# Decoder block step: adaptive norms, pooling, convolution, spatial gating, feed-forward

A Trainium2 kernel in Tile, and a series of changes to it. Each change is traced through the code, then its result is given.

The kernel traces a static list `items` through `drive`, which loads weight tiles ahead within nine `raw` slots, splits each piece two items ahead into a high and a low part, and then issues its matmuls. Each `Piece` multiplies 256 rows of a weight matrix by split activations in three products per contraction tile, summing into four PSUM banks that the whole group shares; the last piece of a group calls `done`. `Ada` items compute the modulation rows `mod` in a `psB` bank and write them to SBUF in a `finish` hook a few items later. VectorE and ScalarE evacuate the banks; together with GpSimd they build norms, branches and residuals, and DMAs store the outputs. Dependencies follow the code's order of reads and writes, and pool slots are reused once every access to a tile is over.

## The inputs

The reference program's inputs, by name, type and shape:

~~~text
x_prompt: float32 [1, 256, 2048]
x_sample: float32 [8, 4, 2048]
state_pool: float32 [1, 8, 15, 512]
state_conv: float32 [1, 8, 2, 1024]
c_prompt: float32 [1, 2048]
c_sample: float32 [8, 2048]
norm1: float32 [1, 2048]
norm2: float32 [1, 2048]
w_ada: float32 [1, 2048, 12288]
b_ada: float32 [1, 12288]
w_in: float32 [1, 2048, 10752]
w_pool_grp: float32 [1, 4, 128, 128]
pool_scale: float32 [1, 512]
w_conv: float32 [1, 3, 1024]
sgu_norm: float32 [1, 512]
w_sgu: float32 [1, 4, 128, 128]
b_sgu: float32 [1, 4, 128]
w_br_pool: float32 [1, 512, 2048]
w_br_conv: float32 [1, 1024, 2048]
w_br_sgu: float32 [1, 512, 2048]
w_out: float32 [1, 2048, 2048]
w_ff1: float32 [1, 2048, 8192]
w_ff2: float32 [1, 8192, 2048]
final_norm: float32 [2048]
~~~

## The kernel

This version passes the check below.

~~~python
from contextlib import ExitStack
import concourse.bass as bass
import concourse.tile as tile
from concourse import mybir
from concourse.masks import make_identity
from concourse._compat import with_exitstack
F32 = mybir.dt.float32
F32R = mybir.dt.float32r
AF = mybir.ActivationFunctionType
ALU = mybir.AluOpType
AX = mybir.AxisListType
P = 128
D = 2048
KT = D // P
TP = 256
NS = 8
TS = 4
T = TP + NS * TS
NSEQ = NS + 1
TU = T + NSEQ + 1
EPS = 1e-6
OFF_P, OFF_XC, OFF_BC, OFF_CC, OFF_U, OFF_V, OFF_G = 0, 512, 1536, 2560, 3584, 4096, 4608
SQRT_2_PI = 0.7978845608028654
RAW = 9
LOOK_SPLIT = 3
@with_exitstack
def decoder_step(ctx: ExitStack, tc: tile.TileContext, A: dict, O: dict):
    nc = tc.nc
    V, S, G, PE = nc.vector, nc.scalar, nc.gpsimd, nc.tensor
    const = ctx.enter_context(tc.tile_pool(name="const", bufs=1))
    rawp = ctx.enter_context(tc.tile_pool(name="rawp", bufs=RAW))
    whp = ctx.enter_context(tc.tile_pool(name="whp", bufs=4))
    wlp = ctx.enter_context(tc.tile_pool(name="wlp", bufs=4))
    actp = ctx.enter_context(tc.tile_pool(name="actp", bufs=16))
    gp = ctx.enter_context(tc.tile_pool(name="gp", bufs=11))
    sp = ctx.enter_context(tc.tile_pool(name="sp", bufs=2))
    psA = ctx.enter_context(tc.tile_pool(name="psA", bufs=6, space=bass.MemoryType.PSUM))
    psB = ctx.enter_context(tc.tile_pool(name="psB", bufs=2, space=bass.MemoryType.PSUM))
    def raw(shape=(P, 2, 512)):
        return rawp.tile(list(shape), F32, tag="raw", name="raw")
    def gtile(shape=(P, 4, T)):
        return gp.tile(list(shape), F32, tag="g", name="g")
    def atile(dt=F32R, shape=(P, 4, TU)):
        return actp.tile(list(shape), dt, tag="act", name="act")
    def bankA():
        return psA.tile([P, 512], F32, tag="acc", name="acc")
    def bankB():
        return psB.tile([P, 512], F32, tag="misc", name="misc")
    c72 = gtile((P, 256))[0:72]
    nc.sync.dma_start(out=c72[0:8, :], in_=A["c_prompt"].rearrange("o (i f) -> (o i) f", f=256))
    nc.sync.dma_start(out=c72[8:72, :], in_=A["c_sample"].rearrange("n (i f) -> (n i) f", f=256))
    xs = []
    for tt, (src, rows) in enumerate(((A["x_prompt"][0, 0:128, :], 128), (A["x_prompt"][0, 128:256, :], 128),
                                      (A["x_sample"].rearrange("n t d -> (n t) d"), 32))):
        halves = []
        for hf in range(2):
            t_ = atile(F32, (P, 1024))
            nc.sync.dma_start(out=t_[:rows], in_=src[:, hf * 1024:(hf + 1) * 1024])
            halves.append(t_)
        xs.append((halves, rows))
    vecs = gtile((P, 2, P))
    vecA = vecs[:, 0, :]
    G.dma_start(out=vecA[0:96], in_=A["b_ada"].rearrange("o (r f) -> (o r) f", f=P))
    G.dma_start(out=vecA[96:112], in_=A["norm1"].rearrange("o (r f) -> (o r) f", f=P))
    G.dma_start(out=vecA[112:128], in_=A["norm2"].rearrange("o (r f) -> (o r) f", f=P))
    NB = 44
    vecB = vecs[0:NB, 1, :]
    G.dma_start(out=vecB[0:4], in_=A["pool_scale"].rearrange("o (r f) -> (o r) f", f=P))
    G.dma_start(out=vecB[4:28], in_=A["w_conv"].rearrange("o k (r f) -> (o k r) f", f=P))
    G.dma_start(out=vecB[28:44], in_=A["final_norm"].rearrange("(r f) -> r f", f=P))
    ident = const.tile([P, P], F32, name="ident")
    make_identity(nc, ident)
    ones = const.tile([P, P], F32, name="ones")
    V.memset(ones, 1.0)
    th = gtile((P, 256))[0:72]
    S.activation(out=th, in_=c72, func=AF.Tanh, scale=0.5)
    V.scalar_tensor_tensor(out=th, in0=th, scalar=1.0, in1=c72, op0=ALU.add, op1=ALU.mult)
    V.tensor_scalar_mul(th, th, 0.5)
    cT = const.tile([P, KT, 32], F32, name="cT")
    V.memset(cT, 0.0)
    cps = bankB()
    for hf in range(2):
        PE.transpose(out=cps[:, hf * 72:hf * 72 + 72], in_=th[:, hf * P:(hf + 1) * P], identity=ident[:72, :72])
    V.tensor_copy(out=cT.rearrange("p (i h) s -> p h i s", h=2)[:, :, :, 0:NSEQ],
                  in_=cps[:, 0:144].rearrange("p (h s i) -> p h i s", h=2, i=8))
    vT = const.tile([P, P + NB], F32, name="vT")
    def prep_vec():
        vps = bankB()
        PE.transpose(out=vps[:, 0:P], in_=vecA, identity=ident)
        PE.transpose(out=vps[:, P:P + NB], in_=vecB, identity=ident[:NB, :NB])
        V.tensor_copy(out=vT, in_=vps[:, 0:P + NB])
    bT, n1T, n2T = vT[:, 0:96], vT[:, 96:112], vT[:, 112:128]
    psT, wcT, fnT = vT[:, 128:132], vT[:, 132:156], vT[:, 156:172]
    H = [None] * 4
    st = {}
    mod = const.tile([P, 6, KT, NSEQ], F32, name="mod")
    def mod_rows(m, k0, n):
        dst = mod[:, m, k0:k0 + n, :]
        V.tensor_tensor(out=dst, in0=dst, in1=bT[:, m * 16 + k0:m * 16 + k0 + n].unsqueeze(2).broadcast_to([P, n, NSEQ]),
                        op=ALU.add)
        if m in (1, 4):
            nT = n1T if m == 1 else n2T
            V.scalar_tensor_tensor(out=dst, in0=dst, scalar=1.0,
                                   in1=nT[:, k0:k0 + n].unsqueeze(2).broadcast_to([P, n, NSEQ]),
                                   op0=ALU.add, op1=ALU.mult)
    class AdaFirst:
        nraw, early = 2, False
        def __init__(self, st, t0, nt, i):
            self.st, self.t0, self.nt, self.i = st, t0, nt, i
            self.nk = 8 // nt
        def load(self):
            self.w = []
            for m in range(2):
                w = raw((P, self.nk, self.nt * P))
                c0 = m * D + self.t0 * P
                r0 = self.i * self.nk * P
                nc.sync.dma_start(out=w, in_=A["w_ada"][0, r0:r0 + self.nk * P, c0:c0 + self.nt * P]
                                  .rearrange("(t p) n -> p t n", p=P))
                self.w.append(w)
        def split(self):
            pass
        def mm(self):
            if self.i == 0:
                self.st["acc"] = bankB()
            acc = self.st["acc"][:, 0:self.nt * P]
            for i in range(self.nk):
                kt = self.i * self.nk + i
                for m in range(2):
                    j = 2 * m + i % 2
                    PE.matmul(out=acc[32 * j:32 * j + 32, :], lhsT=cT[:, kt, :], rhs=self.w[m][:, i, :],
                              start=kt < 2, stop=kt >= KT - 2)
            if self.i == 2 * self.nt - 2:
                self.st["xn"] = normed(X[self.t0 // 4], st["bc1"], self.t0 % 4, self.nt)
            if (self.i + 1) * self.nk == KT:
                ev = sp.tile([P, 512], F32, tag="ev", name="ev", bufs=1)
                S.copy(out=ev[:, 0:self.nt * P], in_=acc)
                return [(1, lambda: self.finish(ev))]
            return []
        def finish(self, ev):
            t0, nt = self.t0, self.nt
            tp = bankB()
            for b in range(nt):
                PE.transpose(out=tp[:, b * P:(b + 1) * P], in_=ev[:, b * P:(b + 1) * P], identity=ident)
            tv = tp[:, 0:nt * P].rearrange("p (b m k s) -> p m b s k", b=nt, m=2, k=2)
            for m in range(2):
                V.tensor_reduce(out=mod[:, m, t0:t0 + nt, :], in_=tv[:, m, :, 0:NSEQ, :], axis=AX.X, op=ALU.add)
                mod_rows(m, t0, nt)
            q, b0 = t0 // 4, t0 % 4
            if H[q] is None:
                H[q] = (atile(), atile())
            modulated(H[q], self.st["xn"], q, 1, 0, b0, nt)
    def ada_first(t0, nt):
        s_ = {}
        return [AdaFirst(s_, t0, nt, i) for i in range(2 * nt)]
    class Ada:
        nraw, early = 2, False
        def __init__(self, st, m, kt):
            self.st, self.m, self.kt = st, m, kt
        def load(self):
            self.w = []
            for hf in range(2):
                w = raw((P, 1024))
                c0 = self.m * D + hf * 1024
                nc.sync.dma_start(out=w, in_=A["w_ada"][0, self.kt * P:(self.kt + 1) * P, c0:c0 + 1024])
                self.w.append(w)
        def split(self):
            pass
        def mm(self):
            if self.kt == 0:
                self.st["acc"] = bankB()
            acc = self.st["acc"]
            for j in range(4):
                PE.matmul(out=acc[32 * j:32 * j + 32, :], lhsT=cT[:, self.kt, :],
                          rhs=self.w[j // 2][:, (j % 2) * 512:(j % 2 + 1) * 512],
                          start=self.kt == 0, stop=self.kt == KT - 1)
            if self.kt == KT - 1:
                ev = sp.tile([P, 512], F32, tag="ev", name="ev", bufs=1)
                S.copy(out=ev, in_=acc)
                return [(2, lambda: self.finish(ev))]
            return []
        def finish(self, ev):
            tp = bankB()
            for b in range(4):
                PE.transpose(out=tp[:, b * P:(b + 1) * P], in_=ev[:, b * P:(b + 1) * P], identity=ident)
            m = self.m
            V.tensor_copy(out=mod[:, m, :, :].rearrange("p (q b) s -> p q b s", b=4),
                          in_=tp.rearrange("p (b q s) -> p q b s", b=4, q=4)[:, :, :, 0:NSEQ])
            mod_rows(m, 0, KT)
    class Piece:
        nraw, early = 1, True
        def __init__(self, st, src, k0, n0, kts, rhs, first, last, done, width=T):
            self.st, self.src, self.k0, self.n0, self.width = st, src, k0, n0, width
            self.kts, self.rhs, self.first, self.last, self.done = kts, rhs, first, last, done
        def load(self):
            self.w = raw()
            nc.sync.dma_start(out=self.w, in_=self.src[self.k0:self.k0 + 256, self.n0:self.n0 + 512]
                              .rearrange("(t p) n -> p t n", p=P))
        def split(self):
            self.wh = whp.tile([P, 2, 512], F32R, tag="wh", name="wh")
            self.wl = wlp.tile([P, 2, 512], F32R, tag="wl", name="wl")
            S.copy(out=self.wh, in_=self.w)
            V.tensor_sub(out=self.wl, in0=self.w, in1=self.wh.bitcast(F32))
        def mm(self):
            if self.first:
                self.st["acc"] = [bankA() for _ in range(4)]
            hooks = []
            for b in range(4):
                acc = self.st["acc"][b][:, 0:self.width]
                bs = slice(b * P, (b + 1) * P)
                for i, kt in enumerate(self.kts):
                    xh, xl = self.rhs(kt)
                    f, l = self.first and i == 0, self.last and i == 1
                    PE.matmul(out=acc, lhsT=self.wh[:, i, bs], rhs=xh, start=f, stop=False)
                    PE.matmul(out=acc, lhsT=self.wh[:, i, bs], rhs=xl, start=False, stop=False)
                    PE.matmul(out=acc, lhsT=self.wl[:, i, bs], rhs=xh, start=False, stop=l)
            if self.last:
                hooks = self.done([a[:, 0:self.width] for a in self.st["acc"]]) or []
            return hooks
    def group(src, n0, kts, rhs, done, krow0=0, width=T):
        st = {}
        np_ = len(kts) // 2
        return [Piece(st, src, krow0 + i * 256, n0, kts[2 * i:2 * i + 2], rhs, i == 0, i == np_ - 1, done, width)
                for i in range(np_)]
    def chunked(src, n0, rhs, done, chunks):
        part = {}
        last = len(chunks) - 1
        def gather(c):
            def fn(ps):
                if c == 0:
                    part["t"] = atile(F32, (P, 4, T))
                t = part["t"]
                for b in range(4):
                    if c == 0:
                        S.copy(out=t[:, b, :], in_=ps[b])
                    else:
                        V.tensor_add(out=t[:, b, :], in0=ps[b], in1=t[:, b, :])
                if c == last:
                    return done([t[:, b, :] for b in range(4)], t)
            return fn
        return [group(src, n0, list(range(t0, t0 + nt)), rhs, gather(c), krow0=t0 * P)
                for c, (t0, nt) in enumerate(chunks)]
    class Call:
        nraw, early = 0, False
        def __init__(self, fn, load=None):
            self.fn, self.ld = fn, load
        def load(self):
            if self.ld:
                self.ld()
        def split(self):
            pass
        def mm(self):
            return self.fn() or []
    def drive(items):
        pend = []
        nl = ns = held = 0
        for i, it in enumerate(items):
            while ns < min(len(items), i + LOOK_SPLIT):
                if nl == ns:
                    held += items[nl].nraw
                    items[nl].load()
                    nl += 1
                items[ns].split()
                if items[ns].early:
                    held -= items[ns].nraw
                ns += 1
                while nl < len(items) and held + items[nl].nraw <= RAW:
                    held += items[nl].nraw
                    items[nl].load()
                    nl += 1
            for h in it.mm():
                pend.append([h[0] + 1, h[1]])
            if not it.early:
                held -= it.nraw
            again = True
            for h in pend:
                h[0] -= 1
            while again:
                again = False
                for h in list(pend):
                    if h[0] <= 0:
                        pend.remove(h)
                        for n in h[1]() or []:
                            pend.append([n[0], n[1]])
                        again = True
        while pend:
            h = min(pend, key=lambda z: z[0])
            pend.remove(h)
            for n in h[1]() or []:
                pend.append([n[0] + h[0], n[1]])
    def split_into(hi, lo, src, scale=None):
        if scale is None:
            S.copy(out=hi, in_=src)
            V.tensor_sub(out=lo, in0=src, in1=hi.bitcast(F32))
        else:
            S.mul(out=hi, in_=src, mul=scale)
            V.scalar_tensor_tensor(out=lo, in0=src, scalar=scale, in1=hi.bitcast(F32),
                                   op0=ALU.mult, op1=ALU.subtract)
    def split_act(src, scale=None):
        hi, lo = atile(), atile()
        split_into(hi[:, :, 0:T], lo[:, :, 0:T], src, scale)
        return hi, lo
    def rstd_of(out, ss, n, rows, name):
        v = sp.tile([P, out.shape[1]], F32, tag=name + "v", name=name + "v", bufs=1)
        t = sp.tile([P, out.shape[1]], F32, tag=name + "t", name=name + "t", bufs=1)
        v, t, out = v[:rows], t[:rows], out[:rows]
        V.tensor_scalar(out=v, in0=ss, scalar1=1.0 / n, scalar2=EPS, op0=ALU.mult, op1=ALU.add)
        S.activation(out=t, in_=v, func=AF.Sqrt)
        V.reciprocal(out=out, in_=t)
        V.tensor_mul(out=t, in0=out, in1=out)
        V.tensor_mul(out=t, in0=t, in1=v)
        V.tensor_scalar(out=t, in0=t, scalar1=-0.5, scalar2=1.5, op0=ALU.mult, op1=ALU.add)
        V.tensor_mul(out=out, in0=out, in1=t)
    TILES = ((0, 128), (128, 128), (256, 32))
    def bcast_rstd(rstd, bank):
        ps = bank()
        for t_, (c0, n) in enumerate(TILES):
            dg = sp.tile([P, P], F32, tag="diag", name="diag")
            V.tensor_scalar_mul(dg[:n, :n], ident[:n, :n], rstd[:n, t_:t_ + 1])
            PE.matmul(out=ps[:, c0:c0 + n], lhsT=ones[:n, :], rhs=dg[:n, :n], start=True, stop=True)
        bc = sp.tile([P, T], F32, tag="rbc", name="rbc", bufs=1)
        S.copy(out=bc, in_=ps[:, 0:T])
        return bc
    def normed(x, bc, b0=0, n=4):
        t = gtile()[:, 0:n, :]
        V.tensor_mul(out=t, in0=x[:, b0:b0 + n, :], in1=bc.unsqueeze(1).broadcast_to([P, n, T]))
        return t
    def modulated(dst, t, q, ms, mh, b0=0, n=4):
        k0 = 4 * q + b0
        for b in range(n):
            V.tensor_scalar(out=t[:, b, 0:TP], in0=t[:, b, 0:TP], scalar1=mod[:, ms, k0 + b, 0:1],
                            scalar2=mod[:, mh, k0 + b, 0:1], op0=ALU.mult, op1=ALU.add)
        ts_ = t[:, :, TP:T].rearrange("p b (n i) -> p b n i", i=TS)
        for m, op in ((ms, ALU.mult), (mh, ALU.add)):
            V.tensor_tensor(out=ts_, in0=ts_,
                            in1=mod[:, m, k0:k0 + n, 1:NSEQ].unsqueeze(3).broadcast_to([P, n, NS, TS]), op=op)
        split_into(dst[0][:, b0:b0 + n, 0:T], dst[1][:, b0:b0 + n, 0:T], t)
    def residual(x, q, b, ps, mg):
        kt = 4 * q + b
        V.scalar_tensor_tensor(out=x[:, b, 0:TP], in0=ps[:, 0:TP], scalar=mod[:, mg, kt, 0:1],
                               in1=x[:, b, 0:TP], op0=ALU.mult, op1=ALU.add)
        t = sp.tile([P, NS * TS], F32, tag="rt", name="rt", bufs=2)
        V.tensor_tensor(out=t.rearrange("p (n i) -> p n i", i=TS), in0=ps[:, TP:T].rearrange("p (n i) -> p n i", i=TS),
                        in1=mod[:, mg, kt, 1:NSEQ].unsqueeze(2).broadcast_to([P, NS, TS]), op=ALU.mult)
        G.tensor_add(out=x[:, b, TP:T], in0=x[:, b, TP:T], in1=t)
    X = [gtile() for _ in range(4)]
    def prep_x():
        ssx = const.tile([P, 3, 2], F32, name="ssx")
        V.memset(ssx, 1.0)
        for tt, (halves, rows) in enumerate(xs):
            for hf in range(2):
                junk = gtile((P, 1024))
                S.activation(out=junk[:rows], in_=halves[hf][:rows], func=AF.Square,
                             accum_out=ssx[:rows, tt, hf:hf + 1])
        for b in range(KT):
            acc = bankA()
            for tt, (halves, rows) in enumerate(xs):
                PE.transpose(out=acc[:, tt * P:tt * P + rows],
                             in_=halves[b // 8][:rows, (b % 8) * P:(b % 8 + 1) * P], identity=ident[:rows, :rows])
            (V.tensor_copy if b % 2 else S.copy)(out=X[b // 4][:, b % 4, :], in_=acc[:, 0:T])
        ss1 = const.tile([P, 3], F32, name="ss1")
        V.tensor_reduce(out=ss1, in_=ssx, axis=AX.X, op=ALU.add)
        r1 = const.tile([P, 3], F32, name="r1")
        rstd_of(r1, ss1, D, P, "n1")
        st["bc1"] = bcast_rstd(r1, bankA)
    def rhs_of(parts, width=T):
        def rhs(kt):
            hi, lo = parts[kt // 4]
            return hi[:, kt % 4, 0:width], lo[:, kt % 4, 0:width]
        return rhs
    wgp = const.tile([P, 4, P], F32, name="wgp")
    sgn = const.tile([P, 512], F32, name="sgn")
    bsg = const.tile([P, 4, P], F32, name="bsg")
    sgT = const.tile([P, 4, P], F32, name="sgT")
    bd = const.tile([32, 4, 32], F32, name="bd")
    rc = const.tile([P, 15], F32, name="rc")
    spT = const.tile([P, 4, 120], F32, name="spT")
    scT = const.tile([P, 8, 16], F32, name="scT")
    def load_consts():
        wsg = st["wsg"] = gtile((P, 4, P))
        nc.sync.dma_start(out=wsg, in_=A["w_sgu"][0].rearrange("g i j -> i g j"))
        st["stp"] = gtile((P, 512))
        nc.sync.dma_start(out=st["stp"][0:120], in_=A["state_pool"][0].rearrange("n k f -> (n k) f"))
        st["stc"] = gtile((P, 1024))
        nc.sync.dma_start(out=st["stc"][0:16], in_=A["state_conv"][0].rearrange("n k f -> (n k) f"))
        nc.sync.dma_start(out=sgn, in_=A["sgu_norm"].broadcast_to([P, 512]))
        nc.sync.dma_start(out=wgp, in_=A["w_pool_grp"][0].rearrange("g c d -> c g d"))
        nc.sync.dma_start(out=bsg.rearrange("p g i -> p (g i)"),
                    in_=A["b_sgu"].rearrange("o g i -> o (g i)").broadcast_to([P, 512]))
    def mask_consts():
        wsg = st["wsg"]
        G.affine_select(out=wsg, in_=wsg, compare_op=ALU.is_ge, fill=0.0, base=0, pattern=[[0, 4], [-1, P]],
                        channel_multiplier=1)
        G.memset(bd, 0.0)
        for t_ in range(15):
            G.memset(rc[:, t_:t_ + 1], 1.0 / (t_ + 1))
        nc.sync.dma_start(out=O["new_pool_sample"][0, :, 0:11, :], in_=A["state_pool"][0, :, 4:15, :])
    def prep_sgu():
        tp = bankB()
        for g in range(4):
            PE.transpose(out=tp[:, g * P:(g + 1) * P], in_=st["wsg"][:, g, :], identity=ident)
        V.tensor_copy(out=sgT.rearrange("p g i -> p (g i)"), in_=tp)
        for n in range(NS):
            G.dma_start(out=bd[4 * n:4 * n + 4, :, 4 * n:4 * n + 4], in_=sgT[0:4, :, 0:4])
    def prep_states():
        stp, stc = st["stp"], st["stc"]
        tp = bankB()
        for g in range(4):
            PE.transpose(out=tp[:, g * 120:(g + 1) * 120], in_=stp[0:120, g * P:(g + 1) * P], identity=ident[:120, :120])
        V.tensor_copy(out=spT.rearrange("p g r -> p (g r)"), in_=tp[:, 0:480])
        tp = bankB()
        for b in range(8):
            PE.transpose(out=tp[:, b * 16:(b + 1) * 16], in_=stc[0:16, b * P:(b + 1) * P], identity=ident[:16, :16])
        V.tensor_copy(out=scT.rearrange("p g r -> p (g r)"), in_=tp[:, 0:128])
    rhs_h = rhs_of(H)
    w_in = A["w_in"][0]
    K16 = list(range(KT))
    BR = [None] * 4
    def gelu2(v):
        t = gtile()
        S.activation(out=t, in_=v, func=AF.Square)
        V.tensor_scalar(out=t, in0=t, scalar1=0.044715, scalar2=1.0, op0=ALU.mult, op1=ALU.add)
        V.tensor_mul(out=t, in0=t, in1=v)
        S.activation(out=t, in_=t, func=AF.Tanh, scale=SQRT_2_PI)
        V.scalar_tensor_tensor(out=v, in0=t, scalar=1.0, in1=v, op0=ALU.add, op1=ALU.mult)
        return v
    def done_v(ps, t):
        st["gv"] = gelu2(t)
        return [(4, v_norm)]
    def v_norm():
        ss = const.tile([P, 3], F32, name="ssv")
        V.memset(ss, 1.0)
        rv = const.tile([P, 3], F32, name="rv")
        st["vt"] = [gtile((P, 512)), gtile((P, 512)), gtile((P, 512))]
        junk = gtile((P, 512))
        for tt, (c0, n) in enumerate(TILES):
            tp = bankB()
            for b in range(4):
                PE.transpose(out=tp[:n, b * P:(b + 1) * P], in_=st["gv"][:, b, c0:c0 + n], identity=ident)
            vt = st["vt"][tt]
            V.tensor_copy(out=vt[:n], in_=tp[:n])
            S.activation(out=junk[:n], in_=vt[:n], func=AF.Square, scale=0.5, accum_out=ss[:n, tt:tt + 1])
        rstd_of(rv, ss, 512, P, "nv")
        V.tensor_scalar_mul(rv, rv, 0.5)
        for tt, (c0, n) in enumerate(TILES):
            vt = st["vt"][tt]
            V.scalar_tensor_tensor(out=vt[:n], in0=vt[:n], scalar=rv[:n, tt:tt + 1], in1=sgn[:n],
                                   op0=ALU.mult, op1=ALU.mult)
        G.dma_start(out=O["new_v_prompt"][0, 0], in_=st["vt"][1])
        G.dma_start(out=O["new_v_sample"][0].rearrange("n t f -> (n t) f"), in_=st["vt"][2][0:32])
        return [(3, spatial)]
    def spatial():
        sg = gtile()
        st["sg"] = sg
        vt = st["vt"]
        for g in range(4):
            gs = slice(g * P, (g + 1) * P)
            ps = bankB()
            for k in range(2):
                PE.matmul(out=ps[:, k * P:(k + 1) * P], lhsT=vt[k][:, gs], rhs=sgT[:, g, :], start=True, stop=True)
            PE.matmul(out=ps[:, TP:T], lhsT=vt[2][0:32, gs], rhs=bd[:, g, :], start=True, stop=True)
            V.tensor_tensor(out=sg[:, g, 0:TP].rearrange("p (k i) -> p k i", k=2),
                            in0=ps[:, 0:TP].rearrange("p (k i) -> p k i", k=2),
                            in1=bsg[:, g, :].unsqueeze(1).broadcast_to([P, 2, P]), op=ALU.add)
            V.tensor_tensor(out=sg[:, g, TP:T].rearrange("p (n i) -> p n i", i=TS),
                            in0=ps[:, TP:T].rearrange("p (n i) -> p n i", i=TS),
                            in1=bsg[:, g, 0:TS].unsqueeze(1).broadcast_to([P, NS, TS]), op=ALU.add)
    def done_u(ps, t):
        gu = gelu2(t)
        V.scalar_tensor_tensor(out=gu, in0=gu, scalar=0.5, in1=st["sg"], op0=ALU.mult, op1=ALU.mult)
        BR[3] = split_act(gu)
    WP = 15 + TP + NS * 19
    def done_p(ps, _):
        fs, ws = [], []
        for h in range(2):
            f = gtile((P, 2, WP))
            V.memset(f[:, :, 0:15], 0.0)
            for i in range(2):
                g = 2 * h + i
                S.copy(out=f[:, i, 15:15 + TP], in_=ps[g][:, 0:TP])
                fsam = f[:, i, 15 + TP:WP].rearrange("p (n k) -> p n k", k=19)
                S.copy(out=fsam[:, :, 15:19], in_=ps[g][:, TP:T].rearrange("p (n i) -> p n i", i=TS))
                G.tensor_copy(out=fsam[:, :, 0:15], in_=spT[:, g, :].rearrange("p (n k) -> p n k", k=15))
            fs.append(f)
        tail = gtile((P, 4, 47))
        for g in range(4):
            f = fs[g // 2][:, g % 2, :]
            G.tensor_copy(out=tail[:, g, 0:15], in_=f[:, TP:TP + 15])
            G.tensor_copy(out=tail[:, g, 15:47].rearrange("p (n i) -> p n i", i=TS),
                          in_=f[:, 15 + TP:WP].rearrange("p (n k) -> p n k", k=19)[:, :, 15:19])
        lad = gtile((P, 2, WP))
        for g in range(4):
            f = fs[g // 2][:, g % 2, :]
            if g % 2 == 0:
                ws.append(gtile((P, 2, WP)))
            cur, off = f, 0
            for s in range(g + 1):
                sh = 1 << s
                nxt = ws[g // 2][:, g % 2, :] if s == g else lad[:, s % 2, :]
                off += sh
                G.tensor_add(out=nxt[:, off:WP], in0=cur[:, off:WP], in1=cur[:, off - sh:WP - sh])
                cur = nxt
        st["ptail"], st["pf"], st["pw"] = tail, fs, ws
        return [(6, pool_diff)]
    def pool_diff():
        d = gtile()
        st["pd"] = d
        for g in range(4):
            f, cur = st["pf"][g // 2][:, g % 2, :], st["pw"][g // 2][:, g % 2, :]
            w = 2 << g
            V.scalar_tensor_tensor(out=d[:, g, 0:TP], in0=cur[:, 15:15 + TP], scalar=1.0 / w, in1=f[:, 15:15 + TP],
                                   op0=ALU.mult, op1=ALU.subtract)
            m = sp.tile([P, 15], F32, tag="edge", name="edge")
            V.tensor_mul(out=m[:, 0:w - 1], in0=cur[:, 15:15 + w - 1], in1=rc[:, 0:w - 1])
            V.tensor_sub(out=d[:, g, 0:w - 1], in0=m[:, 0:w - 1], in1=f[:, 15:15 + w - 1])
            sv = cur[:, 15 + TP:WP].rearrange("p (n k) -> p n k", k=19)[:, :, 15:19]
            fv = f[:, 15 + TP:WP].rearrange("p (n k) -> p n k", k=19)[:, :, 15:19]
            V.scalar_tensor_tensor(out=d[:, g, TP:T].rearrange("p (n i) -> p n i", i=TS), in0=sv, scalar=1.0 / w,
                                   in1=fv, op0=ALU.mult, op1=ALU.subtract)
        return [(2, pool_mm)]
    def pool_mm():
        y = gtile()
        for g in range(4):
            ps = bankB()
            PE.matmul(out=ps[:, 0:T], lhsT=wgp[:, g, :], rhs=st["pd"][:, g, :], start=True, stop=True)
            V.tensor_scalar_mul(y[:, g, :], ps[:, 0:T], psT[:, g:g + 1])
        BR[0] = split_act(y)
        tp = bankB()
        for g in range(4):
            PE.transpose(out=tp[0:47, g * P:(g + 1) * P], in_=st["ptail"][:, g, :], identity=ident)
        o = gtile((P, 512))
        S.copy(out=o[0:47], in_=tp[0:47])
        G.dma_start(out=O["new_pool_prompt"][0, 0], in_=o[0:15])
        for n in range(NS):
            G.dma_start(out=O["new_pool_sample"][0, n, 11:15, :], in_=o[15 + 4 * n:19 + 4 * n])
    WC = 2 + TP + NS * 6
    def done_xc(ps, t):
        st["xc"] = t
    def done_cc(h):
        def done(ps, _):
            z = gtile((P, 4, WC))
            zs = z[:, :, 2 + TP:WC].rearrange("p b (n k) -> p b n k", k=6)
            V.memset(z[:, :, 0:2], 0.0)
            for b in range(4):
                G.tensor_copy(out=zs[:, b, :, 0:2], in_=scT[:, 4 * h + b, :].rearrange("p (n k) -> p n k", k=2))
                V.tensor_mul(out=z[:, b, 2:2 + TP], in0=ps[b][:, 0:TP], in1=st["xc"][:, b, 0:TP])
                V.tensor_mul(out=zs[:, b, :, 2:6], in0=ps[b][:, TP:T].rearrange("p (n i) -> p n i", i=TS),
                             in1=st["xc"][:, b, TP:T].rearrange("p (n i) -> p n i", i=TS))
            cv = gtile((P, 4, WC))
            L = WC - 2
            for b in range(4):
                wk = [wcT[:, k * 8 + 4 * h + b:k * 8 + 4 * h + b + 1] for k in range(3)]
                S.mul(out=cv[:, b, 0:L], in_=z[:, b, 0:L], mul=wk[0])
                V.scalar_tensor_tensor(out=cv[:, b, 0:L], in0=z[:, b, 1:1 + L], scalar=wk[1], in1=cv[:, b, 0:L],
                                       op0=ALU.mult, op1=ALU.add)
                V.scalar_tensor_tensor(out=cv[:, b, 0:L], in0=z[:, b, 2:2 + L], scalar=wk[2], in1=cv[:, b, 0:L],
                                       op0=ALU.mult, op1=ALU.add)
            st["cv", h] = cv
            zt = sp.tile([P, 4, 18], F32, tag="zt", name="zt", bufs=1)
            G.tensor_copy(out=zt[:, :, 0:2], in_=z[:, :, TP:TP + 2])
            for b in range(4):
                G.tensor_copy(out=zt[:, b, 2:18].rearrange("p (n k) -> p n k", k=2), in_=zs[:, b, :, 4:6])
            return [(4, lambda: conv_tail(h, zt))]
        return done
    def conv_tail(h, zt):
        tp = bankB()
        for b in range(4):
            PE.transpose(out=tp[0:18, b * P:(b + 1) * P], in_=zt[:, b, :], identity=ident)
        o = gtile((P, 512))
        S.copy(out=o[0:18], in_=tp[0:18])
        hs = slice(h * 512, (h + 1) * 512)
        G.dma_start(out=O["new_conv_prompt"][0, 0, :, hs], in_=o[0:2])
        G.dma_start(out=O["new_conv_sample"][0, :, :, hs].rearrange("n k f -> (n k) f"), in_=o[2:18])
    def done_bc(h):
        def done(ps, _=None):
            cv = st["cv", h]
            cs = cv[:, :, TP:WC - 2 + 0].rearrange("p b (n k) -> p b n k", k=6)
            y = gtile()
            for b in range(4):
                V.tensor_mul(out=y[:, b, 0:TP], in0=ps[b][:, 0:TP], in1=cv[:, b, 0:TP])
                V.tensor_mul(out=y[:, b, TP:T].rearrange("p (n i) -> p n i", i=TS),
                             in0=ps[b][:, TP:T].rearrange("p (n i) -> p n i", i=TS), in1=cs[:, b, :, 2:6])
            BR[1 + h] = split_act(y)
        return done
    M = [None] * 4
    MH = [None] * 4
    def done_gate(ps):
        t = gtile()
        for b in range(4):
            S.activation(out=t[:, b, :], in_=ps[b], func=AF.Tanh, scale=0.5)
        st["gate"] = t
    def done_br(j, b3):
        def done(ps):
            t = st["gate"]
            if b3 == 0:
                M[j] = gtile()
            for b in range(4):
                dst = M[j] if b3 == 0 else t
                V.scalar_tensor_tensor(out=dst[:, b, :], in0=t[:, b, :], scalar=1.0, in1=ps[b],
                                       op0=ALU.add, op1=ALU.mult)
            if b3:
                G.tensor_add(out=M[j], in0=M[j], in1=t)
        return done
    def split_merged(q):
        MH[q] = split_act(M[q], 0.5)
    sq_acc = const.tile([P, T], F32, name="sq_acc")
    def add_squares(q):
        sq = gtile()
        S.activation(out=sq, in_=X[q], func=AF.Square)
        G.tensor_add(out=sq[:, 0:2, :], in0=sq[:, 0:2, :], in1=sq[:, 2:4, :])
        if q == 0:
            G.tensor_add(out=sq_acc, in0=sq[:, 0, :], in1=sq[:, 1, :])
        else:
            G.tensor_add(out=sq[:, 0, :], in0=sq[:, 0, :], in1=sq[:, 1, :])
            G.tensor_add(out=sq_acc, in0=sq_acc, in1=sq[:, 0, :])
    def done_out(q):
        def done(ps):
            for b in range(4):
                residual(X[q], q, b, ps[b], 2)
            scaled(q)
            add_squares(q)
        return done
    def sum_squares(name):
        ps = bankB()
        ss = const.tile([P, 3], F32, name=name)
        V.memset(ss, 1.0)
        for t_, (c0, n) in enumerate(TILES):
            PE.matmul(out=ps[:n, t_:t_ + 1], lhsT=sq_acc[:, c0:c0 + n], rhs=ones[:, 0:1], start=True, stop=True)
        V.tensor_copy(out=ss[:, 0:2], in_=ps[:, 0:2])
        V.tensor_copy(out=ss[0:32, 2:3], in_=ps[0:32, 2:3])
        r = const.tile([P, 3], F32, name=name + "r")
        rstd_of(r, ss, D, P, name)
        return r
    H2 = [None] * 4
    U = [None] * 4
    def scaled(q):
        t = gtile((P, 4, TU))
        for b in range(4):
            V.tensor_scalar_mul(t[:, b, 0:TP], X[q][:, b, 0:TP], mod[:, 4, 4 * q + b, 0:1])
        V.tensor_tensor(out=t[:, :, TP:T].rearrange("p b (n i) -> p b n i", i=TS),
                        in0=X[q][:, :, TP:T].rearrange("p b (n i) -> p b n i", i=TS),
                        in1=mod[:, 4, 4 * q:4 * q + 4, 1:NSEQ].unsqueeze(3).broadcast_to([P, 4, NS, TS]), op=ALU.mult)
        G.tensor_copy(out=t[:, :, T:T + NSEQ], in_=mod[:, 3, 4 * q:4 * q + 4, :])
        G.memset(t[:, :, T + NSEQ:TU], 0.0)
        U[q] = (atile(), atile())
        split_into(U[q][0], U[q][1], t)
    def norm2_a():
        st["r2"] = sum_squares("n2")
    def norm2_b():
        st["bc2"] = bcast_rstd(st["r2"], bankB)
    def norm2_c(q):
        def fn():
            H2[q] = (atile(), atile())
            modulated(H2[q], normed(X[q], st["bc2"]), q, 4, 3)
        return fn
    F = [None] * 4
    R = [None] * 2
    def done_ff1(i):
        def done(ps):
            r = gtile()
            for b in range(4):
                S.activation(out=r[:, b, :], in_=ps[b], func=AF.Relu)
            V.tensor_mul(out=r, in0=r, in1=r)
            F[i] = split_act(r)
        return done
    def done_ff1_scaled(i):
        def done(ps):
            r = gtile()
            sh = sp.tile([P, 4, NSEQ], F32, tag="shc", name="shc", bufs=1)
            for b in range(4):
                V.tensor_mul(out=r[:, b, :], in0=ps[b][:, 0:T], in1=st["bc2"])
                V.tensor_copy(out=sh[:, b, :], in_=ps[b][:, T:T + NSEQ])
            rs = r[:, :, TP:T].rearrange("p b (n i) -> p b n i", i=TS)
            V.tensor_tensor(out=rs, in0=rs, in1=sh[:, :, 1:NSEQ].unsqueeze(3).broadcast_to([P, 4, NS, TS]), op=ALU.add)
            for b in range(4):
                S.activation(out=r[:, b, 0:TP], in_=r[:, b, 0:TP], func=AF.Relu, bias=sh[:, b, 0:1])
            S.activation(out=r[:, :, TP:T], in_=r[:, :, TP:T], func=AF.Relu)
            V.tensor_mul(out=r, in0=r, in1=r)
            R[i] = r
        return done
    def split_scaled():
        for i in range(2):
            F[i] = split_act(R[i])
    Y = [[None] * 2 for _ in range(3)]
    def done_ff2(q4, j):
        def done(ps):
            for b in range(4):
                residual(X[j], j, b, ps[b], 5)
            if q4 < 3:
                return
            add_squares(j)
            xf = gtile()
            for b in range(4):
                S.mul(out=xf[:, b, :], in_=X[j][:, b, :], mul=fnT[:, 4 * j + b:4 * j + b + 1])
            def out_t():
                for t_, (c0, n) in enumerate(TILES):
                    tp = bankB()
                    for b in range(4):
                        PE.transpose(out=tp[:n, b * P:(b + 1) * P], in_=xf[:, b, c0:c0 + n], identity=ident)
                    if j % 2 == 0:
                        Y[t_][j // 2] = atile(F32, (P, 1024))
                    (V.tensor_copy if t_ % 2 else S.copy)(out=Y[t_][j // 2][:n, (j % 2) * 512:(j % 2 + 1) * 512],
                                                          in_=tp[:n])
            return [(3 if j < 3 else 0, out_t)]
        return done
    def finish():
        r = sum_squares("n3")
        outs = (O["y_prompt"][0, 0:128, :], O["y_prompt"][0, 128:256, :],
                O["y_sample"].rearrange("n t d -> (n t) d"))
        for t_, (c0, n) in enumerate(TILES):
            for hf in range(2):
                y = Y[t_][hf]
                if hf:
                    S.mul(out=y[:n], in_=y[:n], mul=r[:n, t_:t_ + 1])
                else:
                    V.tensor_scalar_mul(y[:n], y[:n], r[:n, t_:t_ + 1])
                nc.sync.dma_start(out=outs[t_][:, hf * 1024:(hf + 1) * 1024], in_=y[:n])
    def interleave(main, extra, tail):
        out, n, done = [], len(main) - tail, 0
        for i, x in enumerate(main):
            while done < len(extra) and done * n <= i * len(extra):
                out.append(extra[done])
                done += 1
            out.append(x)
        return out + extra[done:]
    chunks = [(0, 2), (2, 2), (4, 4), (8, 4), (12, 4)]
    first = [(OFF_V, done_v), (OFF_XC, done_xc), (OFF_CC, done_cc(0)), (OFF_BC, done_bc(0)), (OFF_U, done_u),
             (OFF_P, done_p), (OFF_XC + 512, done_xc), (OFF_CC + 512, done_cc(1))]
    first = [chunked(w_in, n0, rhs_h, dn, chunks) for n0, dn in first]
    a0 = ada_first(*chunks[0])
    fill = []
    for m in (2, 3, 4, 5):
        s_ = {}
        fill += [Ada(s_, m, kt) for kt in range(KT)]
    items = [Call(prep_x)] + a0[0:2] + [Call(prep_vec)] + a0[2:]
    for c in range(len(chunks)):
        ps_ = [x for g_ in first for x in g_[c]]
        ex = ada_first(*chunks[c + 1]) if c + 1 < len(chunks) else fill[0:8]
        mix = interleave(ps_, ex, 2)
        if c == 0:
            mix = mix[:4] + [Call(mask_consts, load_consts)] + mix[4:]
        if c == 1:
            mix = mix[:4] + [Call(prep_states)] + mix[4:8] + [Call(prep_sgu)] + mix[8:]
        items += mix
    main = []
    main += group(w_in, OFF_BC + 512, K16, rhs_h, done_bc(1))
    brw = (A["w_br_pool"][0], A["w_br_conv"][0], A["w_br_sgu"][0])
    brk = ([0, 1, 2, 3], list(range(4, 12)), list(range(12, 16)))
    rhs_br = rhs_of(BR)
    for j in range(4):
        for b3 in range(3):
            main += group(w_in, OFF_G + b3 * D + j * 512, K16, rhs_h, done_gate)
            if j == 3 and b3 == 2:
                main.append(Call(lambda: [split_merged(q) for q in range(3)] and None))
            main += group(brw[b3], j * 512, brk[b3], rhs_br, done_br(j, b3))
    main.append(Call(lambda: split_merged(3)))
    rhs_m = rhs_of(MH)
    for q in range(4):
        main += group(A["w_out"][0], q * 512, K16, rhs_m, done_out(q))
    items += interleave(main[:-27], fill[8:48], 2)
    rhs_u, rhs_h2, rhs_f = rhs_of(U, TU), rhs_of(H2), rhs_of(F)
    w1, w2 = A["w_ff1"][0], A["w_ff2"][0]
    g0 = group(w1, 0, K16, rhs_u, done_ff1_scaled(0), width=TU)
    g1 = group(w1, 512, K16, rhs_u, done_ff1_scaled(1), width=TU)
    g2 = group(w1, 1024, K16, rhs_h2, done_ff1(2))
    g3 = group(w1, 1536, K16, rhs_h2, done_ff1(3))
    mlp = g0[0:3] + [Call(norm2_a)] + g0[3:5] + [Call(norm2_b)] + g0[5:]
    for q in range(4):
        mlp += [g1[2 * q], Call(norm2_c(q)), g1[2 * q + 1]]
    mlp += g2[0:1] + [Call(split_scaled)] + g2[1:] + g3
    items += interleave(main[-27:] + mlp, fill[48:], 4)
    for q4 in range(4):
        if q4:
            for i in range(4):
                items += group(w1, q4 * D + i * 512, K16, rhs_h2, done_ff1(i))
        for j in range(4):
            items += group(w2, j * 512, K16, rhs_f, done_ff2(q4, j), krow0=q4 * D)
    drive(items)
    finish()
_INS = ["x_prompt", "x_sample", "state_pool", "state_conv", "c_prompt", "c_sample", "norm1", "norm2", "w_ada",
        "b_ada", "w_in", "w_pool_grp", "pool_scale", "w_conv", "sgu_norm", "w_sgu", "b_sgu", "w_br_pool",
        "w_br_conv", "w_br_sgu", "w_out", "w_ff1", "w_ff2", "final_norm"]
_OUTS = [("y_prompt", (1, 256, 2048)), ("y_sample", (8, 4, 2048)), ("new_pool_prompt", (1, 1, 15, 512)),
         ("new_conv_prompt", (1, 1, 2, 1024)), ("new_v_prompt", (1, 1, 128, 512)),
         ("new_pool_sample", (1, 8, 15, 512)), ("new_conv_sample", (1, 8, 2, 1024)),
         ("new_v_sample", (1, 8, 4, 512))]
def kernel(**inputs):
    import numpy as _np
    import concourse.bacc as _bacc
    import concourse.tile as _tile
    from concourse import mybir as _mybir
    from concourse.bass_utils import run_bass_kernel_spmd as _run
    nc = _bacc.Bacc("TRN2", target_bir_lowering=False, num_devices=1, dynamic_dma_scratch_size=4096)
    arrays, ins, outs = {}, {}, {}
    for name in _INS:
        a = _np.ascontiguousarray(inputs[name])
        arrays[f"in_{name}"] = a
        ins[name] = nc.dram_tensor(f"in_{name}", a.shape, _mybir.dt.from_np(a.dtype), kind="ExternalInput").ap()
    for name, shape in _OUTS:
        outs[name] = nc.dram_tensor(f"out_{name}", shape, _mybir.dt.float32, kind="ExternalOutput").ap()
    with _tile.TileContext(nc) as tc:
        decoder_step(tc, ins, outs)
    r = _run(nc, [arrays], core_ids=[0])
    return tuple(r.results[0][f"out_{name}"] for name, _ in _OUTS)
~~~

## The check

Each version is built for the chip and then run in the instruction-level simulator with its race detector on. The run must end, and the outputs must be finite and agree with the reference within bounds. A version can fail by a data race (a PSUM bank conflict among them), a semaphore race, a deadlock, NaN or inf, wrong values, a read of memory that it has not written, or a refusal by the build. The simulator fills memory that was never written with NaN and refuses most reads of bytes that still belong to an earlier tile. Tile gives a tile its slot at its first write; tiles of one tag take their slots in the order in which the code first writes them, while other ready work may be reordered; a deadlock over slots is found when the kernel is built.

## Change 1, to the kernel above

~~~diff
--- before.py
+++ after.py
@@ -191,6 +191,7 @@
         def __init__(self, st, src, k0, n0, kts, rhs, first, last, done, width=T):
             self.st, self.src, self.k0, self.n0, self.width = st, src, k0, n0, width
             self.kts, self.rhs, self.first, self.last, self.done = kts, rhs, first, last, done
+            self.later, self.before, self.block = False, [], None
         def load(self):
             self.w = raw()
             nc.sync.dma_start(out=self.w, in_=self.src[self.k0:self.k0 + 256, self.n0:self.n0 + 512]
@@ -200,22 +201,28 @@
             self.wl = wlp.tile([P, 2, 512], F32R, tag="wl", name="wl")
             S.copy(out=self.wh, in_=self.w)
             V.tensor_sub(out=self.wl, in0=self.w, in1=self.wh.bitcast(F32))
+        def products(self, b):
+            acc = self.st["acc"][b][:, 0:self.width]
+            bs = slice(b * P, (b + 1) * P)
+            for i, kt in enumerate(self.kts):
+                xh, xl = self.rhs(kt)
+                f, l = self.first and i == 0, self.last and i == 1
+                PE.matmul(out=acc, lhsT=self.wh[:, i, bs], rhs=xh, start=f, stop=False)
+                PE.matmul(out=acc, lhsT=self.wh[:, i, bs], rhs=xl, start=False, stop=False)
+                PE.matmul(out=acc, lhsT=self.wl[:, i, bs], rhs=xh, start=False, stop=l)
         def mm(self):
             if self.first:
                 self.st["acc"] = [bankA() for _ in range(4)]
-            hooks = []
-            for b in range(4):
-                acc = self.st["acc"][b][:, 0:self.width]
-                bs = slice(b * P, (b + 1) * P)
-                for i, kt in enumerate(self.kts):
-                    xh, xl = self.rhs(kt)
-                    f, l = self.first and i == 0, self.last and i == 1
-                    PE.matmul(out=acc, lhsT=self.wh[:, i, bs], rhs=xh, start=f, stop=False)
-                    PE.matmul(out=acc, lhsT=self.wh[:, i, bs], rhs=xl, start=False, stop=False)
-                    PE.matmul(out=acc, lhsT=self.wl[:, i, bs], rhs=xh, start=False, stop=l)
+            if self.later:
+                return []
+            for b in range(4):
+                for p in self.before + [self]:
+                    p.products(b)
+                if self.block:
+                    self.block(b, self.st["acc"][b][:, 0:self.width])
             if self.last:
-                hooks = self.done([a[:, 0:self.width] for a in self.st["acc"]]) or []
-            return hooks
+                return self.done([a[:, 0:self.width] for a in self.st["acc"]]) or []
+            return []
     def group(src, n0, kts, rhs, done, krow0=0, width=T):
         st = {}
         np_ = len(kts) // 2
@@ -299,17 +306,17 @@
         hi, lo = atile(), atile()
         split_into(hi[:, :, 0:T], lo[:, :, 0:T], src, scale)
         return hi, lo
-    def rstd_of(out, ss, n, rows, name):
+    def rstd_of(out, parts, n, name):
         v = sp.tile([P, out.shape[1]], F32, tag=name + "v", name=name + "v", bufs=1)
         t = sp.tile([P, out.shape[1]], F32, tag=name + "t", name=name + "t", bufs=1)
-        v, t, out = v[:rows], t[:rows], out[:rows]
-        V.tensor_scalar(out=v, in0=ss, scalar1=1.0 / n, scalar2=EPS, op0=ALU.mult, op1=ALU.add)
+        V.memset(v, 1.0)
+        for rows, c0, c1, src in parts:
+            V.tensor_scalar(out=v[:rows, c0:c1], in0=src, scalar1=1.0 / n, scalar2=EPS, op0=ALU.mult, op1=ALU.add)
         S.activation(out=t, in_=v, func=AF.Sqrt)
         V.reciprocal(out=out, in_=t)
-        V.tensor_mul(out=t, in0=out, in1=out)
+        V.scalar_tensor_tensor(out=t, in0=out, scalar=-0.5, in1=out, op0=ALU.mult, op1=ALU.mult)
         V.tensor_mul(out=t, in0=t, in1=v)
-        V.tensor_scalar(out=t, in0=t, scalar1=-0.5, scalar2=1.5, op0=ALU.mult, op1=ALU.add)
-        V.tensor_mul(out=out, in0=out, in1=t)
+        V.scalar_tensor_tensor(out=out, in0=t, scalar=1.5, in1=out, op0=ALU.add, op1=ALU.mult)
     TILES = ((0, 128), (128, 128), (256, 32))
     def bcast_rstd(rstd, bank):
         ps = bank()
@@ -334,14 +341,14 @@
             V.tensor_tensor(out=ts_, in0=ts_,
                             in1=mod[:, m, k0:k0 + n, 1:NSEQ].unsqueeze(3).broadcast_to([P, n, NS, TS]), op=op)
         split_into(dst[0][:, b0:b0 + n, 0:T], dst[1][:, b0:b0 + n, 0:T], t)
-    def residual(x, q, b, ps, mg):
+    def residual(x, q, b, ps, mg, eng=None):
         kt = 4 * q + b
         V.scalar_tensor_tensor(out=x[:, b, 0:TP], in0=ps[:, 0:TP], scalar=mod[:, mg, kt, 0:1],
                                in1=x[:, b, 0:TP], op0=ALU.mult, op1=ALU.add)
         t = sp.tile([P, NS * TS], F32, tag="rt", name="rt", bufs=2)
         V.tensor_tensor(out=t.rearrange("p (n i) -> p n i", i=TS), in0=ps[:, TP:T].rearrange("p (n i) -> p n i", i=TS),
                         in1=mod[:, mg, kt, 1:NSEQ].unsqueeze(2).broadcast_to([P, NS, TS]), op=ALU.mult)
-        G.tensor_add(out=x[:, b, TP:T], in0=x[:, b, TP:T], in1=t)
+        (eng or G).tensor_add(out=x[:, b, TP:T], in0=x[:, b, TP:T], in1=t)
     X = [gtile() for _ in range(4)]
     def prep_x():
         ssx = const.tile([P, 3, 2], F32, name="ssx")
@@ -360,7 +367,7 @@
         ss1 = const.tile([P, 3], F32, name="ss1")
         V.tensor_reduce(out=ss1, in_=ssx, axis=AX.X, op=ALU.add)
         r1 = const.tile([P, 3], F32, name="r1")
-        rstd_of(r1, ss1, D, P, "n1")
+        rstd_of(r1, [(P, 0, 3, ss1)], D, "n1")
         st["bc1"] = bcast_rstd(r1, bankA)
     def rhs_of(parts, width=T):
         def rhs(kt):
@@ -439,7 +446,7 @@
             vt = st["vt"][tt]
             V.tensor_copy(out=vt[:n], in_=tp[:n])
             S.activation(out=junk[:n], in_=vt[:n], func=AF.Square, scale=0.5, accum_out=ss[:n, tt:tt + 1])
-        rstd_of(rv, ss, 512, P, "nv")
+        rstd_of(rv, [(P, 0, 3, ss)], 512, "nv")
         V.tensor_scalar_mul(rv, rv, 0.5)
         for tt, (c0, n) in enumerate(TILES):
             vt = st["vt"][tt]
@@ -619,16 +626,14 @@
             scaled(q)
             add_squares(q)
         return done
-    def sum_squares(name):
+    def sum_squares(name, more=None):
         ps = bankB()
-        ss = const.tile([P, 3], F32, name=name)
-        V.memset(ss, 1.0)
         for t_, (c0, n) in enumerate(TILES):
-            PE.matmul(out=ps[:n, t_:t_ + 1], lhsT=sq_acc[:, c0:c0 + n], rhs=ones[:, 0:1], start=True, stop=True)
-        V.tensor_copy(out=ss[:, 0:2], in_=ps[:, 0:2])
-        V.tensor_copy(out=ss[0:32, 2:3], in_=ps[0:32, 2:3])
+            PE.matmul(out=ps[:n, t_:t_ + 1], lhsT=sq_acc[:, c0:c0 + n], rhs=ones[:, 0:1], start=True, stop=more is None)
+            if more is not None:
+                PE.matmul(out=ps[:n, t_:t_ + 1], lhsT=more[:, c0:c0 + n], rhs=ones[:, 0:1], start=False, stop=True)
         r = const.tile([P, 3], F32, name=name + "r")
-        rstd_of(r, ss, D, P, name)
+        rstd_of(r, [(P, 0, 2, ps[:, 0:2]), (32, 2, 3, ps[0:32, 2:3])], D, name)
         return r
     H2 = [None] * 4
     U = [None] * 4
~~~

The change moves the matmuls of `Piece.mm` into `products`, adds optional deferral fields, shortens the Newton step of `rstd_of`, and feeds it from PSUM in `sum_squares`. Two things are to be checked: whether `v` is fully written, from only those elements of `ps` that matmuls wrote, before `Sqrt` reads it, and whether each `acc` bank receives one `start` and one `stop` around all its products.

`V.memset(v, 1.0)` writes all 128 × 3 elements of `v`. In `sum_squares` the matmuls write `ps[:n, t_:t_ + 1]` with `n` = 128, 128 and 32, and the parts read `ps[:, 0:2]` and `ps[0:32, 2:3]`, exactly those 288 elements. Rows 32 to 127 of column 2 are not read, and `v` keeps 1.0 there. The other callers pass `ss1`, which a reduction of the memset tile `ssx` writes in full, and `ss`, which begins from a memset. `Sqrt` reads `v` after these writes in code order and waits for them. The Newton step gives `out` · (1.5 − 0.5 · `v` · `out`²), the same expression as earlier.

The constructor sets `self.later, self.before, self.block = False, [], None`, so `mm` calls `products` of the piece alone for `b` = 0 to 3. A 16-tile group puts 8 · 2 · 3 = 48 matmuls into each bank. In each bank `start` is true only on piece 0's first matmul, and `stop` only on the third matmul of piece 7's second tile. A one-piece group has six, with start on the first and stop on the sixth. `done` follows all four blocks.

Verdict: it passes the check.

Result: the version passed the check.

## Change 2, on top of change 1

~~~diff
--- before.py
+++ after.py
@@ -705,20 +705,56 @@
                         Y[t_][j // 2] = atile(F32, (P, 1024))
                     (V.tensor_copy if t_ % 2 else S.copy)(out=Y[t_][j // 2][:n, (j % 2) * 512:(j % 2 + 1) * 512],
                                                           in_=tp[:n])
-            return [(3 if j < 3 else 0, out_t)]
+            return [(3, out_t)]
         return done
-    def finish():
-        r = sum_squares("n3")
-        outs = (O["y_prompt"][0, 0:128, :], O["y_prompt"][0, 128:256, :],
-                O["y_sample"].rearrange("n t d -> (n t) d"))
-        for t_, (c0, n) in enumerate(TILES):
-            for hf in range(2):
-                y = Y[t_][hf]
-                if hf:
-                    S.mul(out=y[:n], in_=y[:n], mul=r[:n, t_:t_ + 1])
-                else:
-                    V.tensor_scalar_mul(y[:n], y[:n], r[:n, t_:t_ + 1])
-                nc.sync.dma_start(out=outs[t_][:, hf * 1024:(hf + 1) * 1024], in_=y[:n])
+    def last_group(pieces):
+        o = {}
+        def transposes(b):
+            for t_, (c0, n) in enumerate(TILES):
+                PE.transpose(out=o["tp"][t_][:n, b * P:(b + 1) * P], in_=o["xf"][:, b, c0:c0 + n], identity=ident)
+        def block(b, ps):
+            if b == 0:
+                o["tp"] = [bankA(), bankA(), bankB()]
+                o["xf"], o["sq"] = gtile(), gtile()
+            else:
+                transposes(b - 1)
+            x = X[3][:, b, :]
+            residual(X[3], 3, b, ps, 5, V if b == 3 else G)
+            S.activation(out=o["sq"][:, b, :], in_=x, func=AF.Square)
+            if b < 3:
+                G.tensor_add(out=sq_acc, in0=sq_acc, in1=o["sq"][:, b, :])
+                S.mul(out=o["xf"][:, b, :], in_=x, mul=fnT[:, 12 + b:13 + b])
+            else:
+                V.tensor_scalar_mul(o["xf"][:, b, :], x, fnT[:, 12 + b:13 + b])
+        def done(ps):
+            r = sum_squares("n3", o["sq"][:, 3, :])
+            transposes(3)
+            dst = (O["y_prompt"][0, 0:128, :], O["y_prompt"][0, 128:256, :],
+                   O["y_sample"].rearrange("n t d -> (n t) d"))
+            def store(t_, hf):
+                nc.sync.dma_start(out=dst[t_][:, hf * 1024:(hf + 1) * 1024], in_=Y[t_][hf][:TILES[t_][1]])
+            def scale(eng, t_, hf, c0=0, src=None):
+                n = TILES[t_][1]
+                y = Y[t_][hf][:n, c0:c0 + 512] if hf else Y[t_][hf][:n]
+                eng.tensor_scalar_mul(y, y if src is None else src[:n], r[:n, t_:t_ + 1])
+            class ActMul:
+                @staticmethod
+                def tensor_scalar_mul(out, in_, m):
+                    S.mul(out=out, in_=in_, mul=m)
+            scale(V, 0, 0)
+            store(0, 0)
+            scale(ActMul, 1, 0)
+            store(1, 0)
+            for e, t_ in ((V, 0), (ActMul, 1), (V, 2)):
+                scale(e, t_, 1, 512, o["tp"][t_])
+                scale(e, t_, 1)
+                store(t_, 1)
+            scale(V, 2, 0)
+            store(2, 0)
+        for p in pieces[4:7]:
+            p.later = True
+        pieces[7].before, pieces[7].block, pieces[7].done = pieces[4:7], block, done
+        return pieces
     def interleave(main, extra, tail):
         out, n, done = [], len(main) - tail, 0
         for i, x in enumerate(main):
@@ -778,9 +814,9 @@
             for i in range(4):
                 items += group(w1, q4 * D + i * 512, K16, rhs_h2, done_ff1(i))
         for j in range(4):
-            items += group(w2, j * 512, K16, rhs_f, done_ff2(q4, j), krow0=q4 * D)
+            g_ = group(w2, j * 512, K16, rhs_f, done_ff2(q4, j), krow0=q4 * D)
+            items += last_group(g_) if q4 == 3 and j == 3 else g_
     drive(items)
-    finish()
 _INS = ["x_prompt", "x_sample", "state_pool", "state_conv", "c_prompt", "c_sample", "norm1", "norm2", "w_ada",
         "b_ada", "w_in", "w_pool_grp", "pool_scale", "w_conv", "sgu_norm", "w_sgu", "b_sgu", "w_br_pool",
         "w_br_conv", "w_br_sgu", "w_out", "w_ff1", "w_ff2", "final_norm"]
~~~

The change replaces `finish` with `last_group`, which defers the last group's pieces 4 to 6 into piece 7 and runs residual, squares and transposes block by block, with the scaling by `r` and the stores in a new `done`. Two things are to be checked: whether the four slots of `whp` and `wlp` hold every deferred piece until `products` reads it, and whether `psA` and `psB` hold `acc`, `o["tp"]` and the `ps` of `sum_squares` together.

At each item `drive` has split that item and the two after it, so piece 7 is split while piece 5 is current. Pieces 0 to 3 issue their products in their own `mm`, which frees their `wh` and `wl`. Pieces 4 to 6 return at `if self.later:` and keep theirs. Piece 7 uses the slot that piece 3 freed, which makes four live pairs in pools of four. Piece 7 is the last of `items`, and `for p in self.before + [self]` reads all four pairs in every block.

`psA` has six slots: this group's four `acc` tiles and two of `o["tp"]`. The four of group `j` = 2 are released by that group's `residual` reads. `psB` has two: the third `o["tp"]` and the `ps` of `sum_squares`. The earlier `tp` tiles of `out_t` come first, since hook count 3 runs it after piece 2, and each is released by its copy into `Y`. `scale` reads `o["tp"]` only once `r` exists; `r` needs `ps`, which has its own slot, so nothing waits in a ring.

Verdict: it passes the check.

Result: the version passed the check.

## Change 3, to the kernel above

~~~diff
--- before.py
+++ after.py
@@ -665,7 +665,7 @@
     def done_ff1_scaled(i):
         def done(ps):
             r = gtile()
-            sh = sp.tile([P, 4, NSEQ], F32, tag="shc", name="shc", bufs=1)
+            sh = sp.tile([P, 4, NSEQ], F32, tag="shc", name="shc")
             for b in range(4):
                 V.tensor_mul(out=r[:, b, :], in0=ps[b][:, 0:T], in1=st["bc2"])
                 V.tensor_copy(out=sh[:, b, :], in_=ps[b][:, T:T + NSEQ])
@@ -756,7 +756,7 @@
     rhs_m = rhs_of(MH)
     for q in range(4):
         main += group(A["w_out"][0], q * 512, K16, rhs_m, done_out(q))
-    items += interleave(main[:-27], fill[8:48], 2)
+    items += interleave(main, fill[8:48], 10)
     rhs_u, rhs_h2, rhs_f = rhs_of(U, TU), rhs_of(H2), rhs_of(F)
     w1, w2 = A["w_ff1"][0], A["w_ff2"][0]
     g0 = group(w1, 0, K16, rhs_u, done_ff1_scaled(0), width=TU)
@@ -767,7 +767,7 @@
     for q in range(4):
         mlp += [g1[2 * q], Call(norm2_c(q)), g1[2 * q + 1]]
     mlp += g2[0:1] + [Call(split_scaled)] + g2[1:] + g3
-    items += interleave(main[-27:] + mlp, fill[48:], 4)
+    items += interleave(mlp, fill[48:], 2)
     for q4 in range(4):
         if q4:
             for i in range(4):
~~~

The change gives `shc` the pool's two slots, interleaves all of `main` with `fill[8:48]` under a tail of 10, and interleaves `mlp` alone with `fill[48:]`. Two things are to be checked: whether `mod[:, 5]` is complete before `residual` in `done_ff2` reads it, and whether `mod[:, 4]` is complete before `scaled` in `done_out(0)` reads it.

`mlp` has 10 + 12 + 9 + 8 = 39 items, so a tail of 2 gives `n` = 37. The sixteenth `Ada` of `fill[48:]` enters before item 35, since 15 · 37 = 555 is at most 16 · 35 = 560. Its `finish` writes `mod[:, 5]` two items later. The first `done_ff2` runs in the eighth piece of the `w2` group that follows `mlp`, so this read finds its data.

`main` has 170 items and `done_out(0)` runs in item 145, the eighth piece of the first `w_out` group. `fill[8:48]` ends with the sixteen `Ada` items for `mod[:, 4]`. With a tail of 10, `n` = 160, and the test `done * n <= i * len(extra)` admits entry 39 at 6240 <= 40 · `i`, which is item 156. Only the `finish` after it first writes `mod[:, 4]`. In item 145 `scaled(q)` has already issued `V.tensor_scalar_mul(t[:, b, 0:TP], X[q][:, b, 0:TP], mod[:, 4, 4 * q + b, 0:1])`. Code order puts this read before that write, so it takes bytes of `mod` that nothing has written.

Verdict: it reads memory that it has not written, or goes out of bounds.

Result: the version read memory that it had not written, or went out of bounds.

~~~text
RuntimeError: Attempt to read data for sbuf tensor mod_122 (id: 19) accessed memory that's uninitialized
~~~
